# A change to a kernel

A Trainium2 kernel in raw Bass. Each change is traced through the code before it is run; then its result is given, and at the end why.

## The inputs

From the reference program:

~~~python
D_MODEL = 1024
BATCH = 1
SEQ = 512
DEPTH = 2
N_MIXERS = 2
POOL_WINDOWS = (2, 4, 8, 16)
N_POOL_GROUPS = len(POOL_WINDOWS)
POOL_GROUP_DIM = D_MODEL // N_POOL_GROUPS
HEAD_DIM = 64
N_HEADS = D_MODEL // HEAD_DIM
DIL_CONFIGS = ((128, 1), (512, 4), (2048, 16))
N_DIL_GROUPS = len(DIL_CONFIGS)
ATTN_WIDTH = N_HEADS * HEAD_DIM
QKV_WIDTH = N_DIL_GROUPS * 3 * ATTN_WIDTH
D_FF = 2816
MACARON_WEIGHT = 0.5
ALPHA = (2.0 * DEPTH) ** 0.25
BETA = (8.0 * DEPTH) ** -0.25
LN_EPS = 1e-5
MASK_VALUE = -1e30
RET_HEADS = 4
RET_DK = 64
RET_DV = 128
RET_CHUNK = 128
RET_THETA = 10000.0
DSA_HEADS = 8
DSA_KV_HEADS = 2
DSA_DH = 64
DSA_ROT = DSA_DH // 4
ROPE_THETA = 500000.0
IDX_HEADS = 4
IDX_DH = 64
IDX_ROT = IDX_DH // 4
TOPK_MAX = 256
Q_BLOCK = 128
GLA_HEADS = 4
GLA_DK = 64
GLA_DV = 128
GLA_RANK = 16
GLA_TAU = 16.0
GLA_CHUNK = 64
N_BRANCH = 3
RMS_EPS = 1e-6
RET_W = RET_HEADS * RET_DV
DSA_W = DSA_HEADS * DSA_DH
GLA_W = GLA_HEADS * GLA_DV
_drawn_inputs = setup_inputs
def setup_inputs(seed=0):
    out = dict(first_inputs(seed))
    for name, value in second_inputs(seed + 1).items():
        if name != "x":
            out[name + "_2"] = value
    return out
def setup_inputs(seed=0):
    import zlib
    import numpy as np
    out = dict(_drawn_inputs(seed))
    spreads = {}
    factors = {'pre_norm_2': 5.792,
     'post_norm_2': 8.0,
     'gla_w_lr_2': 8.0,
     'gla_b_lr_2': 49.888,
     'w_br_dsa_2': 4.236}
    for name, (base, spread) in spreads.items():
        noise = np.random.default_rng([zlib.crc32(name.encode()), seed]).standard_normal(out[name].shape)
        drawn = base * np.exp(spread * noise) if base else spread * noise
        out[name] = jnp.asarray(drawn.astype(out[name].dtype))
    for name, factor in factors.items():
        out[name] = (out[name] * factor).astype(out[name].dtype)
    return out
~~~

## The kernel

This version passes the check below. Parts that the changes do not touch are left out, as marked.

~~~python
from contextlib import ExitStack, contextmanager
import numpy as np
import concourse.bass as bass
from concourse import mybir
from concourse.alu_op_type import AluOpType as ALU
ACT = mybir.ActivationFunctionType
AX = mybir.AxisListType
F32 = mybir.dt.float32
F32R = mybir.dt.float32r
I32 = mybir.dt.int32
U8 = mybir.dt.uint8
P = 128
T = 512
LINE = 1024
TT = T // P
D = 1024
KT = D // P
F = 2816
FT = F // P
DOWN_PARTS = (8, 7, 7)
DEPTH = 2
ADA_GROUP = DEPTH * 3 * D // (FT // 2 + 1)
# ... lines 23 to 25 left out
GROUPS = 4
PAD = 8
HEADS = 16
E = 64
QUADS = 4
# ... lines 31 to 44 left out
def constants():
# ... lines 46 to 51 left out
    edges = [(2 << g) * a[np.r_[0:PAD, T - PAD:T]] for g, a in enumerate(inv)]
    c["edges"] = np.concatenate(edges).astype(f32).reshape(1, GROUPS * 2 * PAD)
# ... lines 54 to 90 left out
class Signal:
    def __init__(self, sem):
        self.sem, self.made, self.rolled = sem, 0, None
    def now(self):
        return self.made if self.rolled is None else self.rolled + self.made
    def up(self, ins):
        ins.then_inc(self.sem, 1)
        self.made += 1
        return self.now()
@contextmanager
def rolled(eng, count, raised):
    with eng.Fori(0, count) as i:
        before = {}
        for s, per in raised.items():
            before[s] = (s.made, s.rolled)
            s.rolled = i * per if s.rolled is None else s.rolled + i * per
        yield i
    for s, per in raised.items():
        made, outer = before[s]
        assert s.made == made + per, (s.sem, s.made - made, per)
        s.made, s.rolled = made + per * count, outer
AHEAD = 5
LOG_EXP = "natural_log_exp_and_others"
FFN = dict(gate_act=FT, hid=FT, hid_hi=FT, hid_lo=FT, z_ready=KT + 2)
HALF = T // 2
WHOLE = KT - 2
# ... lines 117 to 123 stand in the diff
ATTN_PAIRS = QUADS * QUAD_PAIRS
ATTN = dict(scored=ATTN_PAIRS, near_done=ATTN_PAIRS, sc_ready=3 * ATTN_PAIRS, nbias=2 * ATTN_PAIRS, probs=2 * ATTN_PAIRS, normed=2 * ATTN_PAIRS,
            t_done=3 * ATTN_PAIRS, pt_copied=3 * ATTN_PAIRS, pv_done=ATTN_PAIRS, lin_ev=18 * QUADS,
            qk_low=4 * QUADS, o_hi=2 * QUADS, o_lo=2 * QUADS, z_ready=KT + 2)
MIXER_ORDER = ("idx_q", "idx_k", "ret_q", "ret_k", "ret_v0", "ret_v1", "ret_g0", "ret_g1",
               "dsa_q0", "dsa_q1", "dsa_kv", "dsa_g0", "dsa_g1", "gla_k", "gla_q", "lr", "mix_ret",
               "gla_v0", "gla_v1", "gla_g0", "gla_g1", "mix_dsa", "mix_gla", "out")
FILL = MIXER_ORDER[2:22]
INDEX_PAIRS = 3 * 2
DSA_PAIRS = 4 * 4
SINGLE = (DSA_PAIRS - 2, DSA_PAIRS)
RET_STEPS = 2 * 4
ROPES = 3 + 4 + 5
LEVELS = 9
MIXER = dict(scored=DSA_PAIRS, sc_ready=DSA_PAIRS, nbias=DSA_PAIRS, probs=2 * DSA_PAIRS, normed=2 * DSA_PAIRS,
# ... lines 139 to 146 left out
             tail_mm=2, o_ev=4, o_sq=TAIL, o_add=WHOLE - 2, o_sum=1, o_var=2, o_root=2, o_std=2, o_scaled=2 * KT, x_out=2 * KT)
class Stage:
    def __init__(self, kind, index, per, base, chunk0):
        self.kind, self.index, self.per, self.base, self.chunk0 = kind, index, per, base, chunk0
        self.index_in_kind = 0
    def at(self, name, n):
        return self.base.get(name, 0) + n
def add(*parts):
    out = {}
    for part in parts:
# ... lines 157 to 160 left out
SIGNALS = ("acc w_hi w_lo gate_act hid hid_hi hid_lo z_ready zsum_ready mean_ready shifted tail_mm sums_ready off_ready off_squared var_ready logs centred sq_ready "
           "var_part std_ready t_ready x_ready xh_ready acts dve_step act_step "
           "u_ready y_mm mixed mixed_hi mixed_lo y_full y_hi y_lo "
# ... lines 164 to 167 left out
class Kernel:
    def __init__(self, nc, dram, stages, ctx):
# ... lines 170 to 197 left out
        self.ps = ctx.enter_context(nc.psum_tensor("ps", [P, 8, T], F32))
        sem = lambda n: ctx.enter_context(nc.semaphore(n))
# ... lines 200 to 202 left out
        self.landed = [[sem(f"landed_{slot}_{part}") for part in ("first", "second")] for slot in ("even", "odd")]
        self.x_in = [sem(f"x_in_{pair}") for pair in range(KT // 2)]
# ... lines 205 to 217 left out
        for kind, index in stages:
# ... lines 219 to 229 left out
    def describe(self, kind):
        return dict(start=self.stage_start, ffn=self.stage_ffn, pool=self.stage_pool, attn=self.stage_attn,
                    mixer=self.stage_mixer, end=self.stage_end)[kind]
    def allocate(self):
        kinds = {s.kind for s in self.stages}
        self.mixes = "mixer" in kinds
        for kind, make in (("ffn", self.memory_ffn), ("pool", self.memory_pool), ("attn", self.memory_attn),
# ... lines 237 to 245 left out
    def beside(w, parts):
        out, at = [], 0
        for first, width in parts:
            out.append((w, 0, KT, (first, 0), width, at))
# ... lines 250 to 253 left out
    def part_source(part, i):
        w, k0, k, (first, per), width = part[:5]
        col = first + per * i if per else first
        return w.rearrange("(k p) n -> p k n", p=P)[:, k0:k0 + k, bass.ds(col, width)]
    def each_chunk(self, eng, raised, body):
        for c0, count, loads in self.segments:
            if count == 1:
                for q, load in enumerate(loads):
                    body(c0 + q, (c0 + q) // 2, (c0 + q) % 2, load, 0)
            else:
                n = len(loads)
                with rolled(eng, count, {self.s[k]: n * per for k, per in raised.items()}) as i:
                    for q, load in enumerate(loads):
                        body(c0 + q + i * n, (c0 + q) // 2 + i * (n // 2), (c0 + q) % 2, load, i)
    def sp_weights(self, sp):
        def load(c, turn, slot, parts, i):
            sp.wait_ge(self.s["w_lo"].sem, 4 * c + 4)
            at = 0
            for half, part in enumerate(parts):
# ... lines 273 to 280 left out
    def pool_weights(self, pool):
        s = self.s
        pool.wait_ge(self.setup, 1)
        def split(c, turn, slot, parts, i):
            n = sum(part[2] * part[4] for part in parts)
            raw, hi, lo = (b[:, slot, 0:n] for b in (self.w_raw, self.wh, self.wl))
            first = 0 if len(parts[0]) == 6 else parts[0][2] * parts[0][4]
            pool.wait_ge(self.landed[slot][0], turn * 16 + 16)
            pool.wait_ge(s["acc"].sem, 2 * c + 2)
            parts = [slice(q * n // 4, (q + 1) * n // 4) for q in range(4)]
            zero, done = self.zero[:, 0:1].to_broadcast([P, n // 4]), []
            def high(q):
                if (q + 1) * n // 4 > first >= q * n // 4:
                    pool.wait_ge(self.landed[slot][1], turn * 16 + 16)
                done.append(s["w_hi"].up(pool.tensor_tensor(hi[:, parts[q]], raw[:, parts[q]], zero, ALU.subtract)))
            def low(q):
                pool.wait_ge(s["w_hi"].sem, done[q])
# ... lines 298 to 306 left out
    def wait_chunk(self, pe, c, quarter=3):
        pe.wait_ge(self.s["w_lo"].sem, PRIMED["w_lo"] + 4 * c + quarter + 1)
    def arrival(self, pe, c, k):
        quarter = lambda t: -(-4 * (t + 1) // k) - 1
        def before(t):
            if t == 0 or quarter(t) > quarter(t - 1):
                self.wait_chunk(pe, c, quarter(t))
        return before
    def product(self, pe, slot, k, width, c0, out, xs, start=True, stop=True, before=None, count=True, t0=0, order=None):
        xh, xl = xs
        order = order or range(k)
        for t in order:
            if before:
                before(t)
            w = slice((t0 + t) * width + c0, (t0 + t) * width + c0 + P)
            for q, (a, b) in enumerate(((self.wh, xh), (self.wh, xl), (self.wl, xh))):
# ... lines 323 to 327 left out
    def x_tile(self, pe, st, later=0):
# ... lines 329 to 333 left out
    def consts(self):
        d = self.dram
        return [(self.ln[:], d["ln"].rearrange("p (a u k) -> p a u k", a=2, u=6)),
                (self.identity[:], d["const_identity"]),
                (self.pool_scale[:], d["pool_scale"]),
                (self.slopes[:], d["const_slopes"].to_broadcast([P, 3 * HEADS])),
# ... lines 340 to 346 left out
    def act_start(self, act, st):
        act.sem_inc(self.s["gate_act"].sem, PRIMED["gate_act"])
        src = self.dram["x_t"].rearrange("(k p) t -> p k t", p=P)
        for pair in range(KT // 2):
            tiles = slice(2 * pair, 2 * pair + 2)
            act.dma_start(self.x[:, tiles], src[:, tiles]).then_inc(self.x_in[pair], 16)
        consts = self.consts()
        def load(first, last):
            for dst, src in consts[first:last]:
                act.dma_start(dst, src).then_inc(self.consts_in, 16)
# ... lines 357 to 370 left out
    def dve_start(self, dve, st):
# ... lines 372 to 376 left out
        for i, v in enumerate((LN_EPS, 4 * LN_EPS, RMS_EPS, np.pi / 2, 4 * RMS_EPS)):
# ... lines 378 to 383 left out
        pe.sem_inc(self.s["acc"].sem, PRIMED["acc"])
        pe.wait_ge(self.setup, 7)
        self.pe_spin(3, 0, 22)
    def pe_begin(self, pe, st):
        s, start = self.s, self.stages[0]
        xh, xl = self.x_parts()
        for n in range(2):
            c = st.chunk0 + n
            for k in range(KT):
# ... lines 393 to 396 left out
                for m in range(2):
                    mm = self.piece(c % 2, 256, m * P, self.ps[:, 2 * n + m], (xh, xl), (k,), k == 0, k == KT - 1)
# ... lines 399 to 404 left out
    def half(ap, h, residue=False):
        if residue:
            return ap.rearrange("q (r p) -> q r p", r=4)[:, :, 64 * h:64 * h + 64]
        return ap[:, HALF * h:HALF * (h + 1)]
    TAIL_BANK, OFF_BANK, VAR_BANK = (6, 2), (4, 6), (5, 7)
    def shift_bank(self, st):
        return 0 if st.kind == "ffn" else 4
    @staticmethod
    def residual(st):
        return 2 * ALPHA if st.kind == "ffn" else ALPHA
    def off(self, h):
        return self.ps[:, self.OFF_BANK[h], 0:HALF]
    def var(self, h):
        return self.ps[:, self.VAR_BANK[h], 0:HALF]
    def rstd(self, h):
        return self.ps[:, self.VAR_BANK[h], HALF:T]
    def tail_square(self, m, h):
        return self.half(self.sq[:, m % 2], h)
    def pe_shift(self, pe, st):
        s = self.s
        pe.wait_ge(s["zsum_ready"].sem, st.at("zsum_ready", 1))
        s["mean_ready"].up(self.nc.tensor.matmul(self.ps[:, self.shift_bank(st)], self.ones[:], self.zsum[:], start=True, stop=True))
    def pe_half_sums(self, pe, st, h, parts=(0, 1, 2)):
        s = self.s
        for what in range(2):
            out, signal = ((self.off(h), "off_ready"), (self.var(h), "var_part"))[what]
            for n in parts:
# ... lines 432 to 434 left out
                else:
                    name = ("z_ready", "sq_ready")[what]
                    pe.wait_ge(s[name].sem, st.at(name, WHOLE + 2 * h + n))
                    part = self.tail_square(n - 1, h) if what else self.half(self.x[:, WHOLE + n - 1], h)
# ... lines 439 to 446 left out
    def pe_first(self, pe, st, residue=False):
        s, c = self.s, st.chunk0
        before = self.stages[self.stages.index(st) - 1]
        if before.kind == "start":
            self.pe_begin(pe, st)
            return
        for h in range(2):
            for step in range(2 * KT):
                for n in range(2):
# ... lines 456 to 464 left out
                    xh, xl = (self.half(a[:, k], h, residue) for a in (self.xh, self.xl))
                    for m in range(2):
                        out = self.half(self.ps[:, 2 * n + m], h, residue)
                        w = slice(k * 256 + m * P, k * 256 + m * P + P)
                        for q, (a, b) in enumerate(((self.wh, xh), (self.wh, xl), (self.wl, xh))):
# ... lines 470 to 472 left out
                if h == 0 and step == 2:
                    self.pe_half_sums(pe, before, 1)
    def pe_last(self, pe, st, chunks, xs, residue=False, sums=None):
        s = self.s
        xh, xl = xs
        at = 0
        sums = sums or self.pe_half_sums
        for n, (c, k, ready) in enumerate(chunks):
# ... lines 481 to 484 left out
            for m, h in (((0, 0), (1, 0), (0, 1), (1, 1)) if last else ((0, 0), (0, 1), (1, 0), (1, 1))):
                if n == 0 and (m, h) == (0, 0) and "z_ready" in st.per:
                    pe.wait_ge(s["z_ready"].sem, st.at("z_ready", 4))
                out = self.tail_out(h, m, residue)
                for t in range(k):
# ... lines 490 to 492 left out
                    for q, (a, b) in enumerate(((self.wh, xh), (self.wh, xl), (self.wl, xh))):
                        mm = self.nc.tensor.matmul(out, a[:, c % 2, w], self.half(b(at + t), h, residue),
# ... lines 495 to 500 left out
    def tail_out(self, h, m, residue=False):
        out = self.ps[:, self.TAIL_BANK[h] + m, 0:HALF]
        return out.rearrange("q (r p) -> q r p", r=4) if residue else out
    def dve_norm_sums(self, dve, st, ev, out_done, residue=False):
        nc, s = self.nc, self.s
        for m in range(2):
            ev(m)
        self.wait_complete(dve, st, KT - 1)
        dve.wait_ge(s["z_ready"].sem, st.at("z_ready", 2))
        s["zsum_ready"].up(nc.vector.tensor_tensor(self.zsum[:], self.x[:, 0], self.x[:, 1], ALU.add))
        dve.wait_ge(s["mean_ready"].sem, st.at("mean_ready", 1))
        mean = self.ps[:, self.shift_bank(st)]
        for m in (*range(2, KT), 0, 1):
            s["shifted"].up(nc.vector.scalar_tensor_tensor(self.x[:, m], mean, -4 / self.residual(st) if m >= 2 else -4.0, self.x[:, m], ALU.mult, ALU.add))
# ... lines 515 to 523 stand in the diff
                steps[n] = s["dve_step"].up(ins)
        def squared(m):
            dve.wait_ge(s["sq_ready"].sem, st.at("sq_ready", m + 1))
            sums(1, self.squares, m)
        dve.wait_ge(s["shifted"].sem, st.at("shifted", KT))
        sums(0, self.x, 1)
        for m in range(2, WHOLE):
            ev(m)
            if m > 2:
                squared(m - 2)
            dve.wait_ge(s["z_ready"].sem, st.at("z_ready", m + 1))
            sums(0, self.x, m)
        squared(WHOLE - 2)
        squared(WHOLE - 1)
        self.dve_norm(dve, st, lambda m, h: self.dve_tail(dve, st, m, h, out_done, residue))
# ... lines 539 to 541 left out
    def dve_tail(self, dve, st, m, h, out_done, residue):
# ... lines 543 to 546 left out
            dve.wait_ge(s["acc"].sem, out_done(m))
        x = self.half(self.x[:, WHOLE + m], h)
        if residue:
            x = self.by_residue(x)
        s["z_ready"].up(self.nc.vector.scalar_tensor_tensor(x, x, self.residual(st), self.tail_out(h, m, residue), ALU.mult, ALU.add))
    def splits(self, kind, index):
        return (kind, index) != ("ffn", 2 * DEPTH - 1)
# ... lines 554 to 561 left out
    def act_norm(self, act, st):
        nc, s = self.nc, self.s
        u, eps = self.ln_of(st.kind, st.index)
        def square(m, h=None):
            if h is None:
                if m < 2:
                    act.wait_ge(s["shifted"].sem, st.at("shifted", WHOLE + m + 1))
                else:
                    act.wait_ge(s["z_ready"].sem, st.at("z_ready", m + 1))
                out, src = self.squares[:, m], self.x[:, m]
            else:
                act.wait_ge(s["z_ready"].sem, st.at("z_ready", WHOLE + 2 * h + m + 1))
                out, src = self.tail_square(m, h), self.half(self.x[:, WHOLE + m], h)
            s["sq_ready"].up(nc.scalar.activation(out, src, ACT.Square))
# ... lines 576 to 596 left out
        for m in range(WHOLE):
# ... lines 598 to 603 left out
        def first(turn):
# ... lines 605 to 615 left out
        first(lambda step: rstd(1, step) if step < 2 else None)
# ... lines 617 to 630 left out
    def split_views(self, st, m, h):
        residue = (st.kind, st.index) == self.BEFORE_ATTN
        full = self.half(self.x[:, m], h)
        return self.half(self.xh[:, m], h, residue), self.by_residue(full) if residue else full, self.half(self.xl[:, m], h, residue)
    BEFORE_ATTN = ("ffn", 2)
    def dve_norm(self, dve, st, tail):
# ... lines 637 to 644 left out
        def centre(m, h):
            if m >= WHOLE:
                dve.wait_ge(s["z_ready"].sem, st.at("z_ready", WHOLE + 2 * h + m - WHOLE + 1))
# ... lines 648 to 655 left out
        def low(m, h):
# ... lines 657 to 660 left out
            s["acts"].up(nc.vector.scalar_tensor_tensor(lo, full, self.ln[:, 1, u, m:m + 1], high.bitcast(F32), ALU.add, ALU.subtract))
# ... lines 662 to 695 left out
        def tiles(h):
# ... lines 697 to 708 left out
        tiles(0)
# ... lines 710 to 713 left out
        tiles(1)
# ... lines 715 to 720 left out
    def pe_entry(self, pe, st):
        s, c = self.s, st.chunk0
        before = self.stages[self.stages.index(st) - 1]
        for h in range(2):
            if h == 0 and before.kind == "ffn":
# ... lines 726 to 735 left out
            for step in range(2 * KT):
                for n, width in ((0, 256), (1, P)):
# ... lines 738 to 742 left out
                    elif k == h == 0 and before.kind == "ffn":
                        pe.wait_ge(s["centred"].sem, before.at("centred", 2 * KT))
# ... lines 745 to 747 left out
                    for m in range(width // P):
                        out = self.half(self.ps[:, self.IDX_K_BANK if n else m], h)
                        w = slice(k * width + m * P, k * width + m * P + P)
                        for q, (a, b) in enumerate(((self.wh, xh), (self.wh, xl), (self.wl, xh))):
# ... lines 752 to 766 left out
    def dve_entry_tiles(self, dve, st, h):
        nc, s, n = self.nc, self.s, st.index
        def low(m):
            dve.wait_ge(s["xh_ready"].sem, st.at("xh_ready", KT * h + m + 1))
            s["acts"].up(nc.vector.scalar_tensor_tensor(self.half(self.xl[:, m], h), self.half(self.mx_h[:, m], h), self.mod[:, n, m:m + 1],
                                                        self.half(self.xh[:, m], h).bitcast(F32), ALU.add, ALU.subtract))
# ... lines 773 to 784 left out
    def pe_exit_sums(self, pe, st, h, parts=(0, 1, 2)):
        s = self.s
        for n in parts:
# ... lines 788 to 790 left out
            else:
                pe.wait_ge(s["o_sq"].sem, st.at("o_sq", WHOLE + 2 * h + n))
# ... lines 793 to 796 left out
    def act_exit(self, act, st):
        nc, s = self.nc, self.s
        enter = self.stages[self.stages.index(st) + 1]
        def tail_square(m, h):
            act.wait_ge(s["o_ev"].sem, st.at("o_ev", 2 * h + m + 1))
            s["o_sq"].up(nc.scalar.activation(self.tail_square(m, h), self.half(self.mx_o[:, WHOLE + m], h), ACT.Square))
# ... lines 803 to 811 left out
        for m in range(WHOLE):
            act.wait_ge(s["acc"].sem, self.acc(self.chunk_of(st, "out", m // 2), m % 2))
# ... lines 814 to 843 left out
    def dve_exit(self, dve, st):
        nc, s, n = self.nc, self.s, st.index
        enter = self.stages[self.stages.index(st) + 1]
        def tail(m, h):
# ... lines 848 to 850 left out
                dve.wait_ge(s["acc"].sem, self.acc(self.chunk_of(st, "out", 3), m))
            s["o_ev"].up(nc.vector.tensor_scalar(self.half(self.mx_o[:, WHOLE + m], h), self.tail_out(h, m), 0.5, None, ALU.mult))
        def tile(m, h):
            o, x = self.half(self.mx_o[:, m], h), self.half(self.x[:, m], h)
            dve.wait_ge(s["o_std"].sem, st.at("o_std", h + 1))
            if m >= WHOLE:
                dve.wait_ge(s["o_ev"].sem, st.at("o_ev", 2 * h + m - WHOLE + 1))
            t = s["o_scaled"].up(nc.vector.tensor_tensor(o, o, self.exit_std(h), ALU.mult))
            dve.wait_ge(s["o_scaled"].sem, t)
            s["x_out"].up(nc.vector.scalar_tensor_tensor(x, o, self.mod[:, n, 2 * KT + m:2 * KT + m + 1], x, ALU.mult, ALU.add))
        for m in range(1, WHOLE):
# ... lines 862 to 864 left out
            ins = nc.vector.tensor_tensor(self.std[:], self.sq[:, 0] if m == 1 else self.std[:], self.sq[:, m % 2], ALU.add)
            s["o_sum" if m == WHOLE - 1 else "o_add"].up(ins)
# ... lines 867 to 881 left out
    def stage_ffn(self, n):
        i, half = divmod(n, 2)
        g, u, d = (self.dram[f"ffn{half + 1}_w_{k}"][i] for k in ("gate", "up", "down"))
# ... lines 885 to 894 left out
        if not self.splits("ffn", n):
            norm.update(xh_ready=0, acts=0, x_ready=3 * KT)
        return add(FFN, norm), [(FT // 2, pairs), (2, down)]
# ... lines 898 to 903 left out
    def pe_ffn(self, pe, st):
        s, c0, ps = self.s, st.chunk0, self.ps
# ... lines 906 to 909 left out
        with rolled(pe, FT // 2 - 1, {s["acc"]: 4, **({s["ada_mm"]: 1} if ada else {})}) as i:
            for part, (c, freed) in enumerate(((c0 + 2, "gate_act"), (c0 + 3, "hid_lo"))):
                for m in range(2):
                    pe.wait_ge(s[freed].sem, st.at(freed, m + 1) + 2 * i)
                    self.product(pe, c % 2, KT, 256, m * P, ps[:, 2 * part + m], self.x_parts(),
                                 before=self.arrival(pe, c + 2 * i, KT) if m == 0 else None)
# ... lines 916 to 919 left out
        c1 = c0 + FT
        xs = (lambda t: self.hid_h[:, t, :]), (lambda t: self.hid_l[:, t, :])
        def ready(k):
            return lambda: pe.wait_ge(s["hid_lo"].sem, st.at("hid_lo", k))
        for pair in range(3):
            k0 = 0
            for part, k in enumerate(DOWN_PARTS):
                c = c1 + 3 * pair + part
                self.wait_chunk(pe, c)
                ready(k0 + k)()
                for m in range(2):
                    n = 2 * pair + m
                    if part == 0:
                        pe.wait_ge(s["z_ready"].sem, st.at("z_ready", n - 3))
                    self.product(pe, c % 2, k, 256, m * P, ps[:, 4 + n % 4], (lambda t, k0=k0: xs[0](k0 + t), lambda t, k0=k0: xs[1](k0 + t)),
                                 start=part == 0, stop=part == 2)
                k0 += k
                if (pair, part) == (1, 0):
                    self.pe_shift(pe, st)
            if ada and pair == 0:
                self.pe_ada(pe, FT // 2, 1)
        self.pe_last(pe, st, [(c1 + 9 + part, k, None) for part, k in enumerate(DOWN_PARTS)], xs)
# ... lines 942 to 944 left out
    def act_ffn(self, act, st):
        nc, s, c0 = self.nc, self.s, st.chunk0
# ... lines 947 to 953 left out
                act.wait_ge(s["acc"].sem, self.acc(c0, m) + 4 * i)
# ... lines 955 to 968 left out
    def dve_ffn(self, dve, st):
        nc, s, c0 = self.nc, self.s, st.chunk0
# ... lines 971 to 975 left out
                dve.wait_ge(s["acc"].sem, self.acc(c0 + 1, m) + 4 * i)
# ... lines 977 to 984 left out
        c1 = c0 + FT
# ... lines 986 to 990 left out
        def ev(m):
            if ada and m == 2:
                self.dve_ada_out(dve, FT // 2, 1)
            dve.wait_ge(s["acc"].sem, self.acc(c1 + 3 * (m // 2) + 2, m % 2))
            self.wait_complete(dve, st, m)
            s["z_ready"].up(nc.vector.scalar_tensor_tensor(self.x[:, m], self.x[:, m], 2 * ALPHA,
                                                           self.ps[:, 4 + m % 4], ALU.mult, ALU.add))
        self.dve_norm_sums(dve, st, ev, lambda m: self.acc(c1 + 11, m))
        if ada:
            self.dve_modulation(dve)
    @staticmethod
    def ln_of(kind, n):
        return {"ffn": [(0, 1), (2, 1), (3, 1), (5, 1)], "pool": [(1, 0)], "attn": [(4, 0)]}[kind][n]
    def dve_then(self, dve, ins):
        dve.wait_ge(self.s["dve_step"].sem, self.s["dve_step"].up(ins))
    def act_then(self, act, ins):
# ... lines 1007 to 1023 stand in the diff
        loads = [self.halves(d["pool_w_in"][0], 0, KT, (256 * g, 0), 256) for g in POOL_ORDER]
        loads.append(self.halves(d["pool_w_group"][0].rearrange("g k n -> (g k) n"), 0, KT, (0, 0), 256))
        return add(POOLED, NORM), [(1, loads), self.out_chunks(d["pool_w_out"][0])]
    def memory_pool(self, own):
        w = T + 2 * PAD
        self.y_h = self.sb("y_h", [P, KT, T], F32R, own)
        self.y_l = self.sb("y_l", [P, KT, T], F32R, own)
        self.padded = self.sb("padded", [P, 2, 2, w], F32, own)
        self.win_a = self.sb("win_a", [P, 2, w], F32, own)
        self.win_b = self.sb("win_b", [P, 2, w], F32, own)
        self.edges = self.sb("edges", [P, GROUPS, 2, PAD], F32, own)
    def wait_group(self, eng, st, j):
        if j < GROUPS - 1:
            eng.wait_ge(self.s["y_mm"].sem, 2 * j + 2)
        else:
            eng.wait_ge(self.s["acc"].sem, self.acc(st.chunk0 + GROUPS, 1))
    def pe_pool(self, pe, st):
        s, ps = self.s, self.ps
        self.pe_first(pe, st)
        for j in range(2, GROUPS):
            c = st.chunk0 + j
            for m in range(2):
                self.product(pe, c % 2, KT, 256, m * P, ps[:, 2 * j + m], self.x_parts(),
                             before=self.arrival(pe, c, KT) if m == 0 else None)
        c = st.chunk0 + GROUPS
        for j, g in enumerate(POOL_ORDER):
            self.wait_chunk(pe, c, g)
            pe.wait_ge(s["mixed_lo"].sem, st.at("mixed_lo", 2 * j + 2))
            for m in range(2):
                mm = self.product(pe, c % 2, 2, 256, m * P, ps[:, 2 * j + m],
                                  ((lambda t: self.y_h[:, 2 * g + t]), (lambda t: self.y_l[:, 2 * g + t])),
# ... lines 1055 to 1062 stand in the diff
                      .to_broadcast([P, GROUPS, 2, PAD])).then_inc(self.tables_in, 16)
        def move(j):
            for m in range(2):
                act.wait_ge(s["acc"].sem, self.acc(st.chunk0 + j, m))
                if j >= 2:
                    act.wait_ge(s["mixed"].sem, st.at("mixed", 2 * j - 2))
                s["u_ready"].up(nc.scalar.activation(self.padded[:, j % 2, m, PAD:PAD + T], ps[:, 2 * j + m], ACT.Copy))
        def high(j):
            for m in range(2):
                act.wait_ge(s["mixed"].sem, st.at("mixed", 2 * j + m + 1))
                s["mixed_hi"].up(nc.scalar.activation(self.y_h[:, POOL_TILES[2 * j + m]], ps[:, 2 * j + m], ACT.Copy))
        def scale(j):
            self.wait_group(act, st, j)
            for m in range(2):
                n, y = POOL_TILES[2 * j + m], ps[:, 2 * j + m]
                t = s["y_full"].up(nc.scalar.activation(y, y, ACT.Copy, scale=self.pool_scale[:, n:n + 1]))
                act.wait_ge(s["y_full"].sem, t)
                s["y_hi"].up(nc.scalar.activation(self.y_h[:, n], y, ACT.Copy))
# ... lines 1081 to 1093 left out
    def dve_pool(self, dve, st):
        nc, s, ps = self.nc, self.s, self.ps
        for b in range(2):
            for a in (0, PAD + T):
                self.dve_then(dve, nc.vector.memset(self.padded[:, b, :, a:a + PAD], 0.0))
        dve.wait_ge(self.tables_in, self.tables_at(st))
        def windows(j):
            g = POOL_ORDER[j]
            src, w, a, b = self.padded[:, j % 2], T + 2 * PAD, self.win_a, self.win_b
            dve.wait_ge(s["u_ready"].sem, st.at("u_ready", 2 * j + 2))
            for level in range(g + 1):
                back, ahead = (1, 0) if level == 0 else (1 << (level - 1),) * 2
                lo = 1 << level if level else 1
                hi = w - (0 if level == 0 else lo)
# ... lines 1108 to 1116 stand in the diff
        def low(j):
            for m in range(2):
                n = POOL_TILES[2 * j + m]
                dve.wait_ge(s["mixed_hi"].sem, st.at("mixed_hi", 2 * j + m + 1))
                s["mixed_lo"].up(nc.vector.tensor_tensor(self.y_l[:, n], ps[:, 2 * j + m], self.y_h[:, n].bitcast(F32), ALU.subtract))
        def scaled_low(j):
            for m in range(2):
                n = POOL_TILES[2 * j + m]
                dve.wait_ge(s["y_hi"].sem, st.at("y_hi", 2 * j + m + 1))
                s["y_lo"].up(nc.vector.tensor_tensor(self.y_l[:, n], ps[:, 2 * j + m], self.y_h[:, n].bitcast(F32), ALU.subtract))
        for j in range(GROUPS):
            windows(j)
            if j == GROUPS - 1:
                scaled_low(0)
            low(j)
        for j in range(1, GROUPS):
            scaled_low(j)
        c1 = st.chunk0 + GROUPS + 1
        def ev(m):
            dve.wait_ge(s["acc"].sem, self.acc(c1 + m // 2, m % 2))
            self.wait_complete(dve, st, m)
            s["z_ready"].up(nc.vector.scalar_tensor_tensor(self.x[:, m], self.x[:, m], ALPHA, ps[:, m % 4], ALU.mult, ALU.add))
        self.dve_norm_sums(dve, st, ev, lambda m: self.acc(c1 + 3, m))
    Q_SCALE = -E ** -0.5
    def stage_attn(self, n):
        w = self.dram["attn_w_qkv"]
        loads = [self.halves(w, 0, KT, (256 * c, 0), 256) for c in range(9 * QUADS)]
        return add(ATTN, NORM), [(1, loads), self.out_chunks(self.dram["attn_w_out"][0])]
# ... lines 1145 to 1180 left out
        nc, s, ps = self.nc, self.s, self.ps
# ... lines 1182 to 1203 left out
        nc, s, ps = self.nc, self.s, self.ps
# ... lines 1205 to 1226 left out
        nc, s, ps = self.nc, self.s, self.ps
# ... lines 1228 to 1254 left out
    def dve_attn_far(self, dve, st, i, hh):
# ... lines 1256 to 1261 left out
        s["sc_ready"].up(self.nc.vector.scalar_tensor_tensor(self.at_sc[:, hh, 0:T], self.dist0[r // 2][:, r % 2], self.slopes[:, quad * 12 + h:quad * 12 + h + 1],
                                                             self.ps[:, self.SCORES + hh], ALU.mult, ALU.add))
    def dve_attn_near(self, dve, st, i):
# ... lines 1265 to 1268 left out
        s["sc_ready"].up(self.nc.vector.tensor_tensor(self.at_sc[:, :, T:T + 2 * P], self.at_bias[:, 2 * tile:2 * tile + 2],
                                                      self.ps[:, self.SCORES_NEAR].rearrange("p (h n) -> p h n", h=2), ALU.add))
# ... lines 1271 to 1275 left out
    def dve_attn_norm(self, dve, st, i, hh):
# ... lines 1277 to 1279 left out
        self.dve_then(dve, nc.vector.reciprocal(rd, self.at_den[:, i % 2, hh:hh + 1]))
# ... lines 1281 to 1291 left out
    def pe_attn_half(self, pe, st, tile, j, m):
        s = self.s
        c, n = st.chunk0 + self.tile_chunk(tile) + j, 2 * (self.tile_chunk(tile) + j) + m
# ... lines 1295 to 1298 left out
        if j < 3:
            for t in range(KT):
                if arrive:
                    arrive(t)
                mm = self.piece(c % 2, 256, m * P, self.ps[:, m], self.x_parts(), (t,), t == 0, t == KT - 1)
# ... lines 1304 to 1308 left out
        for r in (2 * m, 2 * m + 1):
            out = self.ps[:, m, (r % 2) * 256:(r % 2) * 256 + 256]
            for t in range(KT):
# ... lines 1312 to 1314 left out
                for q, (x, b) in enumerate(((xh, self.wh), (xh, self.wl), (xl, self.wh))):
# ... lines 1316 to 1320 left out
    def pe_attn_project(self, pe, st, tile, first=0):
        for j in range(first, self.tile_chunks(tile)):
            for m in range(2):
                yield from self.pe_attn_half(pe, st, tile, j, m)
    def pe_attn_begin_out(self, pe, st):
        s, c = self.s, st.chunk0 + 9 * QUADS
        arrive = self.arrival(pe, c, KT)
        for m, ks in ((0, range(6)), (1, range(6)), (0, (6,)), (1, (6,))):
            pe.wait_ge(s["lin_ev"].sem, st.at("lin_ev", 18 * QUADS - 1 + m))
            for t in ks:
# ... lines 1331 to 1333 left out
                self.piece(c % 2, 256, m * P, self.ps[:, m], self.heads_out(), (t,), t == 0, False)
# ... lines 1335 to 1343 left out
    def pe_attn(self, pe, st):
# ... lines 1345 to 1376 left out
        c1 = st.chunk0 + 9 * QUADS
        self.pe_out(pe, st, c1, self.heads_out(), before=lambda t: pe.wait_ge(s["o_lo"].sem, st.at("o_lo", t + 1)), residue=True, begun=KT - 1)
    def act_attn_half(self, act, st, tile, j, m):
        s = self.s
        c, at = self.tile_chunk(tile) + j, tile % 2
        src = self.ps[:, self.attn_bank(tile, j, m)]
        act.wait_ge(s["acc"].sem, self.acc(st.chunk0 + c, m))
# ... lines 1384 to 1387 left out
        elif j == 3:
            dst, src = self.at_v[:, 0:2, 2 * m:2 * m + 2, at * P:(at + 1) * P], src.rearrange("q (r g n) -> q g r n", r=2, g=2)
        else:
            dst, src = self.third_values(tile // 2, m), src.rearrange("q (r n) -> q r n", r=2)
        s["lin_ev"].up(self.nc.scalar.activation(dst, src, ACT.Copy, scale=scale))
# ... lines 1393 to 1396 left out
    def act_attn(self, act, st):
# ... lines 1398 to 1403 left out
        for i in range(ATTN_PAIRS + 1):
# ... lines 1405 to 1411 left out
            first = sum(self.attn_halves(4 * tile + k) for k in range(at))
            for n in range(first, first + self.attn_halves(i)):
# ... lines 1414 to 1423 left out
    def dve_attn_qk_low(self, dve, st, tile, parts=(0, 1)):
# ... lines 1425 to 1429 left out
    def dve_attn_biases(self, dve, tile):
        quad = tile // 2
        for h in (2 * (tile % 2), 2 * (tile % 2) + 1):
            for g in range(2):
                at = quad * 12 + (g + 1) * 4 + h
                self.dve_then(dve, self.nc.vector.tensor_scalar(self.at_bias[:, h, g * P:(g + 1) * P], self.dist12[:, g], self.slopes[:, at:at + 1], None, ALU.mult))
    def dve_attn(self, dve, st):
        nc, s, ps = self.nc, self.s, self.ps
# ... lines 1438 to 1462 left out
        c1 = st.chunk0 + 9 * QUADS
        def ev(m):
            dve.wait_ge(s["acc"].sem, self.acc(c1 + m // 2, m % 2))
            self.wait_complete(dve, st, m)
            x = self.by_residue(self.x[:, m])
            s["z_ready"].up(nc.vector.scalar_tensor_tensor(x, x, ALPHA, ps[:, m % 4].rearrange("q (r p) -> q r p", r=4), ALU.mult, ALU.add))
        self.dve_norm_sums(dve, st, ev, lambda m: self.acc(c1 + 3, m), True)
    @staticmethod
    def tables_of(stage):
        if stage.kind == "mixer":
            return 0 if stage.index_in_kind else 4
        if stage.kind == "ffn":
# ... lines 1475 to 1481 left out
    def act_ada(self, act, j, pieces):
        w = self.dram["ada_w_2"].rearrange("(k p) n -> p k n", p=P)
        for q in pieces:
            if q >= 2 or not isinstance(j, int):
                act.wait_ge(self.s["ada_mul"].sem, KT * j + 2 * (q - 1))
            src = w[:, 2 * q:2 * q + 2, bass.ds(ADA_GROUP * j, ADA_GROUP)]
            act.dma_start(self.ada_raw[q % 2][:], src).then_inc(self.ada_in[q % 2], 16)
    def dve_ada_sum(self, dve, j):
# ... lines 1490 to 1492 left out
        for k in range(KT):
# ... lines 1494 to 1497 left out
            if k == 0:
                ins = v.tensor_scalar(total, raw, c, None, ALU.mult)
            else:
                dve.wait_ge(s["ada_mul"].sem, t)
                ins = v.scalar_tensor_tensor(total, raw, c, total, ALU.mult, ALU.add)
            t = s["ada_mul"].up(ins)
# ... lines 1504 to 1509 left out
    def dve_ada_out(self, dve, j, bank):
# ... lines 1511 to 1513 left out
        s["ada_out"].up(self.nc.vector.scalar_tensor_tensor(mod, self.ps[:, bank, 0:n], float(D), b, ALU.mult, ALU.add))
    def dve_modulation(self, dve):
# ... lines 1516 to 1518 left out
        s["mod_ready"].up(nc.vector.scalar_tensor_tensor(scale, scale, 1.0, self.norms[:, 0], ALU.add, ALU.mult))
        s["mod_ready"].up(nc.vector.tensor_tensor(gate, gate, self.norms[:, 1], ALU.mult))
    def stage_mixer(self, n):
# ... lines 1522 to 1527 left out
        merge = {name: MERGE + b * D for b, name in enumerate(("mix_ret", "mix_dsa", "mix_gla"))}
# ... lines 1529 to 1558 left out
        def at(name, slot, shape, dt=F32):
            return self.nc.alloc_sbuf_tensor_at(name, shape, dt, offset=base + slot * T * 4)
# ... lines 1561 to 1568 left out
        self.st = at("st_a", 28, [P, 2, T]), at("st_b", 36, [P, 2, T])
# ... lines 1570 to 1583 left out
    def chunk_of(self, st, name, at=0):
        return st.chunk0 + self.mixer_chunk[name] + at
# ... lines 1586 to 1590 left out
    def piece(self, slot, stride, c0, out, xs, ks, first=True, last=True):
        xh, xl = xs
        for t in ks:
            w = slice(t * stride + c0, t * stride + c0 + P)
            for q, (a, b) in enumerate(((self.wh, xh), (self.wh, xl), (self.wl, xh))):
                mm = self.nc.tensor.matmul(out, a[:, slot, w], b(t), start=first and t == ks[0] and q == 0,
                                           stop=last and t == ks[-1] and q == 2)
        return mm
# ... lines 1599 to 1609 left out
    def pe_project_pieces(self, pe, st, name, at=0, before=None):
        c = self.chunk_of(st, name, at)
        for m in range(2):
            self.wait_bank(pe, st, self.lin(name) + m)
            for ks in self.KPARTS:
                if m == 0:
                    self.wait_chunk(pe, c, ks[0] // 2 + 1)
                mm = self.piece(c % 2, 256, m * P, self.ps[:, m], self.x_parts(), ks, ks[0] == 0, ks[0] == 4)
# ... lines 1618 to 1620 left out
    def pe_value_pieces(self, pe, st, name):
# ... lines 1622 to 1624 left out
        for m in range(2):
            self.wait_bank(pe, st, self.lin(name) + m)
            for r in (2 * m, 2 * m + 1):
                out = self.ps[:, m, (r % 2) * 256:(r % 2) * 256 + 256]
                for t in range(KT):
                    w = slice(t * 256, t * 256 + 256)
                    for q, (x, b) in enumerate(((xh, self.wh), (xh, self.wl), (xl, self.wh))):
# ... lines 1632 to 1661 left out
    def pe_project(self, pe, st, name, mp=0, at=0, before=None, halves=(0, 1), between=None):
# ... lines 1663 to 1685 left out
        s, ps = self.s, self.ps[:, m]
        act.wait_ge(s["acc"].sem, self.acc(self.chunk_of(st, name), m))
# ... lines 1688 to 1720 left out
        nc, part = self.nc, self.la_part
        self.act_then(act, nc.scalar.activation(part, z, ACT.Abs))
        self.act_then(act, nc.scalar.activation(part, part, ACT.Exp, scale=-1.0))
# ... lines 1724 to 1726 left out
        act.wait_ge(s["acc"].sem, self.acc(self.chunk_of(st, name, n), 0))
# ... lines 1728 to 1758 left out
        dve.wait_ge(s["acc"].sem, self.acc(self.chunk_of(st, name, n), 1))
# ... lines 1760 to 1778 left out
    def pe_rope(self, pe, st, name):
        s = self.s
        n = self.ROPE_ORDER.index(name)
        src, table, half = self.rope_tile(name)
# ... lines 1783 to 1796 left out
    def dve_angles(self, dve, st, table):
# ... lines 1798 to 1804 left out
        src = ang
        for parts in ((TWO_PI_A, TWO_PI_B, TWO_PI_C), (TWO_PI_A, TWO_PI_B + TWO_PI_C)):
            self.dve_then(dve, v.tensor_scalar(n, src, 1 / (2 * np.pi), ROUND, ALU.mult, ALU.add))
            self.dve_then(dve, v.tensor_scalar(n, n, -ROUND, None, ALU.add))
            for part in parts:
                self.dve_then(dve, v.scalar_tensor_tensor(out, n, -part, src, ALU.mult, ALU.add))
                src = out
        s["angles"].up(v.tensor_scalar(out, out, PI_SAFE, -PI_SAFE, ALU.min, ALU.max))
    def act_positions(self, act, st):
        d = self.dram
        act.wait_ge(self.s["hid"].sem, st.at("hid", FT))
        for dst, src in ((self.sg[:, 0].bitcast(I32), d["positions_2"].to_broadcast([P, T])), (self.freq[:, 0:1], d["const_freq_ret"]),
                         (self.freq[:, 1:2], d["const_freq_dsa"])):
            act.dma_start(dst, src).then_inc(self.tables_in, 16)
# ... lines 1819 to 1839 left out
        both = self.ps[:, 6:8, 0:width]
        s["idx_relu"].up(self.nc.scalar.activation(both, both, ACT.Relu, scale=E ** -0.5))
    def dve_index_pair(self, dve, st, u):
        nc, s = self.nc, self.s
        qt, p = u // 2 + 1, u % 2
        width, at = (qt + 1) * P, self.SCORE_AT[qt]
        out = self.score[:, at:at + width]
        dve.wait_ge(s["idx_relu"].sem, st.at("idx_relu", u + 1))
        for hh in range(2):
            h = 2 * p + hh
            src, w = self.ps[:, 6 + hh, 0:width], self.iw[:, qt, h:h + 1]
            if h == 0:
                ins = nc.vector.tensor_scalar(out, src, w, 0.0, ALU.mult, ALU.add)
            else:
                ins = nc.vector.scalar_tensor_tensor(out, src, w, out, ALU.mult, ALU.add)
            dve.wait_ge(s["idx_acc"].sem, s["idx_acc"].up(ins))
# ... lines 1856 to 1956 left out
            act.wait_ge(s["acc"].sem, self.acc(self.chunk_of(st, "mix_ret", 7), 1))
        else:
            act.wait_ge(s["br_full"].sem, st.at("br_full", n - 3))
            act.wait_ge(s["acc"].sem, self.acc(self.chunk_of(st, "mix_dsa", 7), 1))
# ... lines 1961 to 2013 left out
    def pe_ret_scores(self, pe, st, i):
        nc, s = self.nc, self.s
        pair, jt = divmod(i, 4)
# ... lines 2017 to 2023 left out
    def dve_ret_decay(self, dve, st, i):
        s = self.s
        pair, jt = divmod(i, 4)
# ... lines 2027 to 2030 left out
    def pe_ret_out(self, pe, st, i):
        nc, s = self.nc, self.s
        pair, jt = divmod(i, 4)
# ... lines 2034 to 2050 left out
        nc, s, ps = self.nc, self.s, self.ps
# ... lines 2052 to 2065 left out
        for n, (j, i, w, at) in enumerate(todo):
# ... lines 2067 to 2084 left out
        for odd, src in ((1, self.gf[:]), (0, self.gr[:])):
            s["ex_ready"].up(nc.scalar.activation(self.blocks(self.gx[:, l % 2], l, odd), self.blocks(src, l, odd), ACT.Exp, scale=1 / 16))
    def act_across(self, act, st, tt, l):
        nc, s = self.nc, self.s
        for hh in range(2):
# ... lines 2090 to 2094 left out
            for (a, b), (c, d) in parts:
                ins = nc.scalar.activation(self.so[:, hh, a:b], self.ps[:, bank, c:d], ACT.Copy)
# ... lines 2097 to 2118 left out
        for odd, src in ((1, self.gq[:, tt]), (0, self.gk[:, tt])):
            x = self.blocks(self.gx[:, l % 2], l, odd)
            s["qk_ready"].up(v.tensor_tensor(x, x, self.blocks(src, l, odd), ALU.mult))
    def dve_level_copy(self, dve, st, tt, l):
        nc, s = self.nc, self.s
        mask = self.masks[:, 7 if l < 0 else l].unsqueeze(1).to_broadcast([P, TT, P])
        for hh in range(2):
# ... lines 2126 to 2129 left out
            src = self.ps[:, self.level_bank(tt, l, hh)].rearrange("p (a t) -> p a t", a=TT)
            s["lvl_cp"].up(nc.vector.copy_predicated(dst, mask, src))
    def pe_gla_out(self, pe, st, tt):
        nc, s, ps = self.nc, self.s, self.ps
# ... lines 2134 to 2149 left out
        s, ps = self.s, self.ps
# ... lines 2151 to 2236 left out
        s, ps, name = self.s, self.ps, "mix_gla"
# ... lines 2238 to 2257 left out
    def act_tables(self, act, st):
        d = self.dram
        act.wait_ge(self.s["mod_ready"].sem, 2)
        for dst, src in ((self.swap[:, 0], d["const_swap_ret"]),
                         (self.swap[:, 1], d["const_swap_dsa"]), (self.causal[:], d["const_causal"]),
                         (self.masks[:], d["const_level_masks"].rearrange("p (l t) -> p l t", l=8))):
            act.dma_start(dst, src).then_inc(self.tables_in, 16)
    def act_mixer(self, act, st):
        nc, s, ps = self.nc, self.s, self.ps
# ... lines 2267 to 2272 left out
        act.wait_ge(s["acc"].sem, self.acc(c, 0))
        s["lin_ev"].up(nc.scalar.activation(self.ik[:], ps[:, self.IDX_K_BANK], ACT.Copy))
        s["ga_ready"].up(nc.scalar.activation(self.ga, ps[LOW_AT:LOW_AT + 16, self.IDX_K_BANK], ACT.Copy))
        act.wait_ge(s["acc"].sem, self.acc(c, 1))
# ... lines 2277 to 2357 left out
        act.wait_ge(s["acc"].sem, self.acc(self.chunk_of(st, "mix_gla", self.LAST_GATES[m // 2]), m % 2))
# ... lines 2359 to 2362 left out
        dve.wait_ge(s["acc"].sem, self.acc(self.chunk_of(st, "mix_gla", self.LAST_BRANCHES[m // 4]), m % 4 // 2))
# ... lines 2364 to 2372 left out
        nc, s, ps = self.nc, self.s, self.ps
# ... lines 2374 to 2480 left out
        for st in self.stages:
# ... lines 2482 to 2520 left out
    part = lambda g, kind, at, n: np.arange(n) + g * 3072 + kind * 1024 + at
# ... lines 2522 to 2541 left out
def kernel(**inputs):
# ... lines 2543 to 2546 left out
    dram = {n[3:]: nc.dram_tensor(n, a.shape, mybir.dt.from_np(a.dtype), kind="ExternalInput").ap() for n, a in given.items()}
    dram["out_t"] = nc.dram_tensor("out_t", (D, T), F32, kind="ExternalOutput").ap()
# ... lines 2549 to 2551 left out
~~~

## The check

Each version is built for the chip and then run in the instruction-level simulator with its race detector on. The run must end, and the outputs must be finite and agree with the reference within bounds. A version can fail by a data race, a semaphore race, a deadlock, NaN or inf, wrong values, a read of memory that it has not written, or a refusal by the build. The simulator fills memory that was never written with NaN and refuses most reads of bytes that still belong to an earlier tile.

## Change 1, to the kernel above

~~~diff
--- before.py
+++ after.py
@@ -117,7 +117,7 @@
 TAIL = KT + 2
 NORM = dict(zsum_ready=1, mean_ready=1, shifted=KT, tail_mm=2, sq_ready=TAIL, sums_ready=2, off_ready=2, off_squared=2, var_part=2, var_ready=2,
             logs=2, std_ready=2, centred=2 * KT, t_ready=2 * KT, x_ready=KT, xh_ready=2 * KT, acts=2 * KT)
-POOL_ORDER = (0, 1, 2, 3)
+POOL_ORDER = (1, 2, 3, 0)
 POOL_TILES = tuple(2 * g + m for g in POOL_ORDER for m in range(2))
 POOLED = dict(u_ready=KT, mixed=KT, mixed_hi=KT, mixed_lo=KT, y_full=KT, y_hi=KT, y_lo=KT, z_ready=KT + 2)
 QUAD_PAIRS = 2 * 4
@@ -515,9 +515,10 @@
         steps = {}
         def sums(n, src, m):
             out = (self.zsum, self.std)[n]
+            part = out if st.kind == "ffn" else self.ps[:, self.VAR_BANK[n]]
             if m > 1:
                 dve.wait_ge(s["dve_step"].sem, steps[n])
-            ins = nc.vector.tensor_tensor(out, src[:, 0] if m == 1 else out, src[:, m], ALU.add)
+            ins = nc.vector.tensor_tensor(out if m == WHOLE - 1 else part, src[:, 0] if m == 1 else part, src[:, m], ALU.add)
             if m == WHOLE - 1:
                 s["sums_ready"].up(ins)
             else:
@@ -1007,17 +1008,19 @@
         act.wait_ge(self.s["act_step"].sem, self.s["act_step"].up(ins))
     def out_chunks(self, w):
         return (2, [self.halves(w, 0, KT, (256 * mp, 512), 256) for mp in range(2)])
-    def pe_out(self, pe, st, c1, xs, before=None, residue=False, begun=0):
-        for pair in range(3):
+    def pe_out(self, pe, st, c1, xs, before=None, residue=False, begun=0, first=0):
+        for pair in range(first, 3):
             self.wait_chunk(pe, c1 + pair)
             for m in range(2):
                 n = 2 * pair + m
                 if n >= 4:
                     pe.wait_ge(self.s["z_ready"].sem, st.at("z_ready", n - 3))
                 done = begun if pair == 0 else 0
+                if n == 2:
+                    done = KT // 2
+                    self.piece((c1 + pair) % 2, 256, m * P, self.ps[:, n], xs, range(done), True, False)
+                    self.pe_shift(pe, st)
                 self.product(pe, (c1 + pair) % 2, KT, 256, m * P, self.ps[:, n % 4], xs, start=not done, before=before if n == 0 else None, order=range(done, KT))
-                if n == 2:
-                    self.pe_shift(pe, st)
         self.pe_last(pe, st, [(c1 + 3, KT, None)], xs, residue)
     def stage_pool(self, n):
         d = self.dram
@@ -1055,8 +1058,16 @@
                                   count=j == GROUPS - 1, t0=2 * g)
                 if j < GROUPS - 1:
                     s["y_mm"].up(mm)
-        self.pe_out(pe, st, st.chunk0 + GROUPS + 1, ((lambda t: self.y_h[:, t]), (lambda t: self.y_l[:, t])),
-                    before=lambda t: pe.wait_ge(s["y_lo"].sem, st.at("y_lo", POOL_TILES.index(t) + 1)))
+        c1, ys = st.chunk0 + GROUPS + 1, ((lambda t: self.y_h[:, t]), (lambda t: self.y_l[:, t]))
+        self.wait_chunk(pe, c1)
+        for n, tiles in ((0, POOL_TILES[:6]), (1, POOL_TILES[:6]), (0, POOL_TILES[6:]), (1, POOL_TILES[6:])):
+            for t in tiles:
+                if n == 0:
+                    pe.wait_ge(s["y_lo"].sem, st.at("y_lo", POOL_TILES.index(t) + 1))
+                mm = self.piece(c1 % 2, 256, n * P, ps[:, n], ys, (t,), t == POOL_TILES[0], t == POOL_TILES[-1])
+            if tiles[-1] == POOL_TILES[-1]:
+                s["acc"].up(mm)
+        self.pe_out(pe, st, c1, ys, first=1)
     def act_pool(self, act, st):
         nc, s, ps = self.nc, self.s, self.ps
         act.dma_start(self.edges[:], self.dram["const_edges"].rearrange("a (g e t) -> a g e t", g=GROUPS, e=2)
@@ -1108,9 +1119,8 @@
                 self.dve_then(dve, nc.vector.tensor_tensor(a[:, :, lo:hi], src[:, :, lo - back:hi - back],
                                                            src[:, :, lo + ahead:hi + ahead], ALU.add))
                 src, a, b = a, b, a
-            for e, at in enumerate((PAD, T)):
-                edge = src[:, :, at:at + PAD]
-                self.dve_then(dve, nc.vector.tensor_tensor(edge, edge, self.edges[:, g, e].unsqueeze(1).to_broadcast([P, 2, PAD]), ALU.mult))
+            edge = src[:, :, PAD:PAD + T].rearrange("p m (e t) -> p m e t", t=PAD)[:, :, 0:T // PAD:T // PAD - 1]
+            self.dve_then(dve, nc.vector.tensor_tensor(edge, edge, self.edges[:, g].unsqueeze(1).to_broadcast([P, 2, 2, PAD]), ALU.mult))
             for m in range(2):
                 u = ps[:, 2 * j + m]
                 s["mixed"].up(nc.vector.scalar_tensor_tensor(u, src[:, m, PAD:PAD + T], 0.5 ** (g + 1), u, ALU.mult, ALU.subtract))
~~~

### Trace

1. Hunks in diff order.
   - H1: `POOL_ORDER = (1, 2, 3, 0)`, so `POOL_TILES = (2,3,4,5,6,7,0,1)`. This touches the order of the input chunks, y tiles and group weights.
   - H2: `sums` in `dve_norm_sums`. Outside ffn, partial sums go to `self.ps[:, self.VAR_BANK[n]]`: bank 5 for n=0, bank 7 for n=1, 512 fp32 columns. The last partial goes to `zsum`/`std`.
   - H3: `pe_out` gains `first`. For n == 2 it does half the product with `piece`, then `pe_shift` (bank 4), then the rest.
   - H4: `pe_pool` does pair 0 of the output itself, in banks 0 and 1, in `POOL_TILES` order, and raises `acc`.
   - H5: the two edge multiplies of `windows` become one, of shape [P,2,2,8], raising `dve_step` one time fewer per group.

2. H1. Does anything printed still assume that group j sits at position j?
   - Loads use `256 * g for g in POOL_ORDER`, so chunk j holds group POOL_ORDER[j].
   - Group weights stay in g order, and the product takes `t0=2 * g`, inputs `2 * g + t` and quarter `g`. At j=0, g=1 it waits for quarter 1, reads weight tiles 2,3 and y tiles 2,3, and writes banks 0,1. At j=3, g=0 it takes tiles 0,1 and banks 6,7.
   - `low`, `high`, `scale` and `scaled_low` all index with `POOL_TILES[2 * j + m]`.
   The group chunk's `acc` is raised at j=3, behind every other group on PE, whose matmuls complete in program order. H1 is consistent in the printed lines.

3. H1 with the window buffers. Can a level read columns that were not freshly written?
   - Level 0 writes win_a [1,528). Level 1 writes win_b [2,526) from columns 1 to 527. Level 2 writes win_a [4,524). Level 3 writes win_b [8,520) from 4 to 524. Each range lies within the preceding one.
   - Does the next group overwrite a window that `mixed` is still reading? `low(j)` waits for `mixed_hi` 2j+2, and ACT raises that only after `mixed` 2j+2. At j=3 no window follows.
   Closed by the `mixed_hi` wait.

4. H5. The view `src[:, :, 8:520]` splits into 64 blocks of 8. `0:64:63` selects blocks 0 and 63, that is columns 8..15 and 512..519, the old `PAD` and `T` spans. `self.edges[:, g]` is [P,2,8], and unsqueezed and broadcast it is [P,2,2,8], so e pairs with e.
   Is the operand legal? It has three free dimensions with steps 528, 504 and 1, and the partition stays in dim 0. The Trainium skill's scalar-operand page gives tensor_tensor three 3-D patterns. Output and first input are the identical pattern. `dve_step` waits use the value returned by `up`, so the lower count needs no constant. H5 holds.

5. H4. First trip: n=0, t=2 waits for `y_lo` 1, then writes bank 0 with start set. `y_lo` 1 is `scaled_low(0)`, m=0, the last reader of bank 0. At n=0, t=7 it waits for `y_lo` 6. n=1 then starts bank 1, whose reader was `y_lo` 2. Next n=0 takes tiles 0,1 after `y_lo` 7 and 8, and n=1 takes the same.
   Start is set only at t=2, stop at t=1. The two open groups are in different banks, so neither clears the other's bits. `acc` rises twice, n=0 then n=1, matching `self.acc(c1 + m // 2, m % 2)`. The weights are covered by `wait_chunk(pe, c1)` at its default quarter 3. H4 closes.

6. H3. At n=2, `done = 4`: `piece` runs tiles 0..3 into bank 2 with start, `pe_shift` writes bank 4, and `product` with `start=not done`, which is False, runs tiles 4..7. The shift's start clears bank 4 only.
   Could the earlier `pe_shift` deadlock? It waits for `zsum_ready`, which needs `ev(0)` and `ev(1)`, hence only the `acc` of chunk c1, already raised ahead of it on PE. In the pool stage bank 4 was last read at `y_lo` 5, and PE has waited for 8. H3 closes.

7. H2, legality. For m=1 the inputs are two SBUF tiles and the output is PSUM. For m=2..4 one input is PSUM. For m=5 (WHOLE - 1) PSUM is read and `zsum`/`std` written. That is at most one PSUM input on VectorE and fp32 writes, which is legal. Each m>1 waits for `steps[n]`. The m=1 write precedes every read.

8. H2, bank 5. The other user named for bank 5 is `var(0)`/`rstd(0)`. The tail banks are `TAIL_BANK = (6, 2)` plus m: 6, 7, 2, 3. Bank 5 is not a tail bank. The waits inside `pe_half_sums` for n=0 are in left-out lines, so bank 5 is not judged further.

9. H2, bank 7. `tail_out(h=0, m=1)` is `self.ps[:, 6 + 1, 0:HALF]`, which is bank 7. How long does DVE hold it? The DVE order after the shifts is:
   - `sums(0, x, 1)`; m=2: `ev(2)`, sum;
   - m=3: `ev(3)` raises `z_ready` to 4, then `squared(1)` makes the first write of bank 7;
   - m=4: `ev(4)`, then `squared(2)` reads and writes bank 7;
   - m=5: `ev(5)`, then `squared(3)`;
   - then `squared(4)`, and `squared(5)`, which reads the sum in bank 7 for the last time and writes `std`.

10. When does PE write bank 7? `pe_out` runs n=4 (waits for `z_ready` 1) and n=5 (waits for `z_ready` 2), then calls `pe_last` with the single chunk `(c1 + 3, KT, None)`. As the only chunk it presumably takes the `last` order (0,0),(1,0),(0,1),(1,1), with bank 6 first and bank 7 second. The printed wait is `pe.wait_ge(s["z_ready"].sem, st.at("z_ready", 4))`, at (0,0) only.
    `z_ready` 4 is `ev(3)`, before even `squared(1)`. It orders nothing against `squared(1)` to `squared(5)`. The `ready` entry is None. Lines 481-484 and 490-492 are left out, but in the code before the change nothing on DVE used bank 7 for sums, so the diff adds no order there.

11. Could real progress separate them anyway? `ev(5)` needs `acc` of n=5, the product directly in front of `pe_last`. Once it finishes, PE needs only 24 half-width matmuls into bank 6 before bank 7. After the same event DVE still has `ev(5)`, `squared(3)`, `sums(0, x, 5)`, `squared(4)` and `squared(5)`, the last also waiting for ACT's square of tile 5.
    At the Trainium skill's PSUM rate for VectorE, (120 + 512)/0.96, each is about 0.66 µs, over 3 µs in all. PE's 24 matmuls of 256 columns take about 2.6 µs warm. Weight arrival may delay PE, but no semaphore does. The accesses are unordered and overlap in bytes: DVE covers columns 0..511, PE columns 0..255.

12. Consequence. A matmul may overwrite the sum of squares, or `squared(4)` may overwrite the tail product. The Trainium skill's PSUM page also makes two engines on one bank and quadrant a collision. The attn stage shares `dve_norm_sums` and `pe_last`, so it repeats the fault.

13. Weighing. H1, H3, H4 and H5 close. H2 puts the running sum of squares in bank 7 while PE may write the h=0, m=1 tail there with only `z_ready` 4 between them. Wrong values would follow from the same cause, but the unordered access is met first, in the pool stage's norm. A data race is the forecast.

Verdict before the run: it fails with a data race (chance of passing: 5 in 100).

### Result

The version failed with a data race.

~~~text
PsumBankConflict: PSUM bank conflict (core 0): PE WRITE(ps) and the earlier DVE WRITE(ps) both use PSUM bank 7, partitions 0-31, and nothing orders them: the earlier instruction is DVE instruction #312 and engine PE is only synchronized with DVE instructions through #305.
Prior Instruction I-22953 : DVE TensorTensor wait:S[dve_step]>=31 out=[dt.float32@ps_set+3584:[[4096, 128], [1, 512]]] in=[dt.float32@ps_set+3584:[[4096, 128], [1, 512]], dt.float32@squares_set+1536:[[4096, 128], [1, 512]]] op=AluOpType.add  update:S[dve_step]++1
Current Instruction I-6039 :  PE Matmult out=[dt.float32@ps_set+3584:[[4096, 128], [1, 256]]] in=[dt.float32r@y_h_set:[[4096, 128], [1, 256]], dt.float32r@wh_set+128:[[4096, 128], [1, 128]]] start_tensor_calc=True stop_tensor_calc=False tile_size=(128, 128) tile_position=(0, 0) 
~~~

## Trying a fix

Steps 9 to 11 found it: DVE #312, writing `ps` at byte 3584 (bank 7) after adding `squares` tile 3, is `squared(3)`; PE's 256-column tail product knows DVE only through #305. Both sums need banks that `tail_out` never uses: 4 and 5.

~~~diff
--- before.py
+++ after.py
@@ -516,5 +516,5 @@
         def sums(n, src, m):
             out = (self.zsum, self.std)[n]
-            part = out if st.kind == "ffn" else self.ps[:, self.VAR_BANK[n]]
+            part = out if st.kind == "ffn" else self.ps[:, (self.OFF_BANK, self.VAR_BANK)[n][0]]
             if m > 1:
                 dve.wait_ge(s["dve_step"].sem, steps[n])
~~~

The running sums now use bank 4, whose mean is dead once `shifted` reaches KT, and bank 5. The products and tails use 0 to 3, 6 and 7. `off(0)` and `var(0)` take over after `zsum` and `std` are final, since their matmuls likely begin with those sums. No count or space changes. The risk is a left-out order in `pe_half_sums`, or a bank 5 user in the attention stage that the first fault hid. Chance of passing: 86 in 100.

The patched version passed the check.

The pass confirms that moving the sums off bank 7 removes the conflict and that banks 4 and 5 raise none; the patched version was not run on a chip. It cures the fault: both partial sums stay in PSUM and no wait is added. The offset 3584 in the message counts fp32 elements, not bytes as the try says: 3584 / 512 is bank 7, while byte 3584 would lie in bank 1. The first matmuls of `pe_half_sums` were guessed from left-out lines.

## Why change 1 failed

The deciding rule is the message's: same bank and partitions, no order. By the PSUM rule that step 12 names, a TensorE write meeting a VectorE access in one bank and quadrant at the same time raises an error, and a VectorE write that collides is mostly dropped, so a chip is exposed to harm whenever the two overlap in time (not run). Before the change the sums stayed in `zsum` and `std`, in SBUF, so bank 7 held none.

The trace in hindsight. Steps 9 and 10 decided it, and the result confirms the pool stage and the h=0, m=1 output.

Step 8 is false in "The other user named for bank 5 is `var(0)`/`rstd(0)`": `ps[:, 2 * j + m]` at j=2, m=1 is bank 5 as well, read until `y_lo` 6, for which PE waits.

Step 6 is too narrow in "hence only the `acc` of chunk c1": `ev` and `dve_norm_sums` also call `self.wait_complete`, whose body is left out, so the text printed does not close that deadlock question; the patched version keeps the earlier `pe_shift` and met no deadlock. Step 10's order inside `pe_last` ("presumably") was a guess over left-out lines, and the message does not show it. Step 8 left bank 5 open; the patched version puts the squares' sum there and passed. Step 12's attn repeat was not run by itself; the changed `part` line moves those sums off bank 7 as well.

To carry over. When a partial sum moves from SBUF into a PSUM bank, list every access that another engine makes to the same quadrants of that bank, and check that each is ordered either before the first write of the sum or after its last read. A wait for an earlier evacuation does not cover the sum's later accesses.
